# A change to a kernel

A Trainium2 kernel in raw Bass. Each change is traced through the code before it is run; then its result is given, and at the end why.

## The inputs

From the reference program:

~~~python
D_MODEL = 1024
BATCH = 1
SEQ = 256
DEPTH = 2
HEAD_DIM = 64
H_SB = 4
H_FOX = 4
H_MLA = 4
H_DIL = 4
N_HEADS_OUT = H_SB + H_FOX + H_MLA + H_DIL
D_MIX = N_HEADS_OUT * HEAD_DIM
Q_BLOCK = 128
ROPE_THETA = 10000.0
MLA_Q_LORA = 256
MLA_KV_LORA = 128
MLA_NOPE = 64
MLA_ROPE = 32
MLA_V = HEAD_DIM
DIL_BRANCHES = ((128, 1), (512, 4), (2048, 16))
N_BR = len(DIL_BRANCHES)
N_SB = 3 * H_SB * HEAD_DIM
N_FOX = 3 * H_FOX * HEAD_DIM + H_FOX
N_MLA = MLA_Q_LORA + MLA_KV_LORA + MLA_ROPE
N_DIL = 3 * N_BR * H_DIL * HEAD_DIM
N_IN = N_SB + N_FOX + N_MLA + N_DIL
N_GROUPS = 4
EXPERTS_PER_GROUP = 4
N_EXPERTS = N_GROUPS * EXPERTS_PER_GROUP
TOP_K = 2
D_EXPERT = 512
MOE_BLOCK = 256
LN_EPS = 1e-5
RMS_EPS = 1e-6
D_FF = ((8 * D_MODEL // 3 + 127) // 128) * 128
FFN_HALF = 0.5
N_SUB = 3
ML_HEADS = 4
ML_QK = D_MODEL // 2
ML_V = D_MODEL
ML_DK = ML_QK // ML_HEADS
ML_DV = ML_V // ML_HEADS
ML_CHUNK = 64
ML_IN = 2 * ML_QK + 2 * ML_V + 2 * ML_HEADS
MB_EXPAND = 2
MB_GROUPS = 4
def setup_inputs(seed=0):
    out = dict(first_inputs(seed))
    for name, value in second_inputs(seed + 1).items():
        if name != "x":
            out[name + "_2"] = value
    return out
def setup_inputs(seed=0):
    import zlib
    import numpy as np
    out = dict(_drawn_inputs(seed))
    spreads = {}
    factors = {'b_forget': 3.361,
     'g_cq': 7.152,
     'g_ckv': 5.346,
     'g_head': 4.293,
     'b_group': 8.0,
     'b_expert': 8.0,
     'mb_conv_b_2': 8.0,
     'mb_D_2': 3.714}
    for name, (base, spread) in spreads.items():
        noise = np.random.default_rng([zlib.crc32(name.encode()), seed]).standard_normal(out[name].shape)
        drawn = base * np.exp(spread * noise) if base else spread * noise
        out[name] = __import__('jax').numpy.asarray(drawn.astype(out[name].dtype))
    for name, factor in factors.items():
        out[name] = (out[name] * factor).astype(out[name].dtype)
    return out
~~~

## The kernel

This version passes the check below. Parts that the changes do not touch are left out, as marked.

~~~python
from contextlib import ExitStack, contextmanager
import numpy as np
import concourse.bass as bass
from concourse import mybir
F32 = mybir.dt.float32
F32R = mybir.dt.float32r
ALU = mybir.AluOpType
ACT = mybir.ActivationFunctionType
AX = mybir.AxisListType.X
P = 128
RAW = 3
SPLIT = 2
PIECE = 2048
# ... lines 14 to 18 left out
    def at(self, more=0, times=1, per=1):
        value = times * ((self.count + more) // per)
        for i, n in self.around:
            value = i * (n * times // per) + value
        return value
    def add(self, n=1):
        self.count += n
TALLIES = ("raw", "piece", "proj", "tr_act", "tr_dve", "turn", "row", "y", "mlp", "pe_step",
           "act_step", "dve_step", "head", "group", "gathered", "block", "even", "odd", "fixed", "chunk", "ada", "over", "root")
class Tallies:
    def __init__(self):
        self.raw, self.piece, self.proj = Tally(), Tally(), Tally()
        self.tr_act, self.tr_dve, self.turn, self.row = Tally(), Tally(), Tally(), Tally()
# ... lines 32 to 36 left out
        self.all = (self.raw, self.piece, self.proj, self.tr_act, self.tr_dve, self.turn, self.row,
# ... lines 38 to 42 left out
    def add(self, **more):
        for name, n in more.items():
            self.all[TALLIES.index(name)].add(n)
    @contextmanager
    def loop(self, engine, n, per):
        before = self.counts()
# ... lines 49 to 60 left out
def shape_constants(S):
# ... lines 62 to 82 left out
    return {
# ... lines 84 to 90 left out
        "c_slot": np.broadcast_to(np.arange(512, dtype=np.float32), (P, 512)).copy(),
        "c_row": expert_rows(),
        "c_weight": sublayer_weights(),
        "c_rank": np.broadcast_to(16.0 - np.arange(16, dtype=np.float32), (P, 16)).copy(),
# ... lines 95 to 101 left out
def build(nc, A, out):
    S, D = A["x"].shape[1:]
    L = A["w_in"].shape[0]
    NT = S // P
    KD = D // P
    E, FE = A["w1"].shape[1], A["w1"].shape[3]
    DFF = A["ffn_w1_2"].shape[3]
    HD = 64
    ALPHA = (2.0 * L) ** 0.25
    N_IN = A["w_in"].shape[2]
# ... lines 112 to 114 left out
    MB_DI, MB_G, MB_H = 2048, 4, 32
# ... lines 116 to 118 left out
    with ctx:
        def sb(name, shape):
            return ctx.enter_context(nc.sbuf_tensor(name, shape, F32))
        def sem(name):
            return ctx.enter_context(nc.semaphore(name))
        def at(name, shape, dtype, where):
            return nc.alloc_sbuf_tensor_at(name, shape, dtype, offset=where)
# ... lines 126 to 129 left out
        ring = sb("ring", [P, RAW, PIECE])
        ring_at = nc.sbuf_base - 4 * RAW * PIECE
        w_hi = ctx.enter_context(nc.sbuf_tensor("w_hi", [P, SPLIT, PIECE], F32R))
        w_lo = ctx.enter_context(nc.sbuf_tensor("w_lo", [P, SPLIT, PIECE], F32R))
        assert nc.sbuf_base == ring_at + 4 * (RAW + 2 * SPLIT) * PIECE
        X = sb("X", [P, NT, D])
        Y = sb("Y", [P, NT, D])
        proj_all, proj_at = region("proj", NT * N_IN)
        feat_all, feat_at = region("feat", 28 * S)
        wide, wide_at = region("wide", 4096)
        heads_all, heads_at = region("heads", 6 * 384)
        temp = sb("temp", [P, 3072])
        kv_all, kv_at = region("kv", NT * 512)
        kv = kv_all[:, :].rearrange("p (t n) -> p t n", t=NT)
        proj = proj_all[:, :].rearrange("p (t n) -> p t n", t=NT)
        feat = feat_all[:, :].rearrange("p (b s) -> p b s", s=S)
        heads = heads_all[:, :].rearrange("p (b n) -> p b n", n=384)
        K4 = 4 * KD * S
        XTh = at("XTh", [P, KD, S], F32R, wide_at)
        XTl = at("XTl", [P, KD, S], F32R, wide_at + K4)
# ... lines 150 to 161 left out
        moe_w = at("moe_w", [P, RAW + 2 * SPLIT, PIECE], F32, ring_at)
        fixed_w = [moe_w[:, 2 * k:2 * k + 2, :] for k in range(3)]
        fixed_w.append(proj_all[:, 4096:4096 + 2 * PIECE].rearrange("p (a n) -> p a n", a=2))
        over_w = [moe_w[:, 6, :], temp[:, 0:PIECE], heads_all[:, 0:PIECE]]
# ... lines 166 to 172 left out
        moe_y = temp[:, 2048:3072].rearrange("p (a n) -> p a n", n=512)
# ... lines 174 to 182 left out
        ident = sb("ident", [P, P])
# ... lines 184 to 201 left out
        conv_w = sb("conv_w", [P, 4, 24])
# ... lines 203 to 217 left out
        ps = ctx.enter_context(nc.psum_tensor("ps", [P, 8, 512], F32))
        w_router = temp[:, 0:L * KD * 20].rearrange("p (l k n) -> p l k n", l=L, k=KD)
# ... lines 220 to 229 left out
        piece_done = sem("piece_done")
# ... lines 231 to 233 left out
        proj_act = sem("proj_moved_by_act")
        proj_dve = sem("proj_moved_by_dve")
# ... lines 236 to 251 left out
        stored = sem("stored")
        scores_ready = sem("scores_ready")
        logits_ready = sem("logits_ready")
        probs_ready = sem("probs_ready")
        probs_turned = sem("probs_turned")
        probsT_ready = sem("probsT_ready")
        output_ready = sem("output_ready")
        output_used = sem("output_used")
        ada_added = sem("ada_added")
# ... lines 261 to 266 stand in the diff
        weights_ready = sem("weights_ready")
        state_out = sem("state_out")
        state_used = sem("state_used")
        ones_set = sem("ones_set")
        pick_ready = sem("pick_ready")
        xh_ready = sem("xh_ready")
        xl_ready = sem("xl_ready")
        slots_ready = sem("slots_ready")
        gather_to_act = sem("gathered_for_act")
# ... lines 276 to 325 left out
        def load_piece(sp, t, source):
            slot = t.raw.count % RAW
            blocks, n = source.shape[1:]
            sp.wait_ge(raw_used, t.raw.at(1))
            sp.dma_start(ring[:, slot, 0:blocks * n].rearrange("p (k n) -> p k n", n=n),
                         source).then_inc(raw_ready[slot], 16)
            t.add(raw=1)
        def blocks_of(w):
            return w.rearrange("(k p) n -> p k n", p=P)
        def raw_arrived(eng, t, ahead):
            i = t.raw.count + ahead
            eng.wait_ge(raw_ready[i % RAW], t.raw.at(RAW + ahead, 16, RAW))
        def split_scalar(act, t, n=PIECE, raw_ahead=0):
            raw_arrived(act, t, t.ahead + raw_ahead)
            act.wait_ge(piece_done, t.piece.at(1 + t.ahead))
            i = (t.piece.count + t.ahead) % SPLIT
            j = (t.raw.count + t.ahead + raw_ahead) % RAW
            nc.scalar.copy(w_hi[:, i, 0:n], ring[:, j, 0:n]).then_inc(hi_ready, 1)
            t.ahead += 1
        def split_vector(dve, t, n=PIECE, raw_ahead=0):
            dve.wait_ge(hi_ready, t.piece.at(1 + t.ahead))
            i = (t.piece.count + t.ahead) % SPLIT
            j = (t.raw.count + t.ahead + raw_ahead) % RAW
            nc.vector.tensor_tensor(w_lo[:, i, 0:n], ring[:, j, 0:n], w_hi[:, i, 0:n].bitcast(F32),
                                    ALU.subtract).then_inc(raw_used, 1)
            t.ahead += 1
        def used(t):
            t.add(raw=1, piece=1)
            t.ahead -= 1
        def split_arrived(pe, t, raw_ahead=0):
            pe.wait_ge(raw_used, t.raw.at(RAW + 1 + raw_ahead))
        def parts(t, n):
            i = t.piece.count % SPLIT
            b = PIECE // n
            return tuple(w[:, i, 0:b * n].rearrange("p (k n) -> p k n", n=n) for w in (w_hi, w_lo))
        def product(out, stat, moving, start, stop):
            (sh, sl), (mh, ml) = stat, moving
            nc.tensor.matmul(out, sh, mh, start=start, stop=False)
            nc.tensor.matmul(out, sh, ml, start=False, stop=False)
            return nc.tensor.matmul(out, sl, mh, start=False, stop=stop)
        def products_ready(eng, t, more=1):
            eng.wait_ge(piece_done, t.piece.at(more + SPLIT))
        KH = KD // 2
        x_lhs = lambda b, tt: (XTh[:, b, tt * P:(tt + 1) * P], XTl[:, b, tt * P:(tt + 1) * P])
        def project_sync(sp, t, w, c0, widths):
            for n in widths:
                for k0 in range(0, w.shape[0], KH * P):
# ... lines 373 to 379 stand in the diff
                for k in range(depth):
                    split_arrived(pe, t)
                    wh, wl = parts(t, n)
                    for tt in range(NT):
                        for b in range(KH):
                            last = product(ps[:, 2 * (j % 2) + tt, 0:n], lhs(k * KH + b, tt),
                                           (wh[:, b, :], wl[:, b, :]),
                                           start=(k == 0 and b == 0), stop=(k == depth - 1 and b == KH - 1))
# ... lines 388 to 397 stand in the diff
                    if k < depth - 1:
                        if sizes:
                            split(eng, t, sizes.pop(0))
                        t.add(piece=0)
                    else:
                        if sizes:
                            split(eng, t, sizes.pop(0))
                        eng.wait_ge(piece_done, t.piece.at(1 + SPLIT + k))
                        take(j, ps[:, 2 * (j % 2) + tt, 0:n]).then_inc(proj_act if tt == 0 else proj_dve, 1)
# ... lines 407 to 412 stand in the diff
        def to_proj(eng, tt, c0, widths):
            starts = [c0 + sum(widths[:j]) for j in range(len(widths))]
            def take(j, src):
                dst = proj[:, tt, starts[j]:starts[j] + widths[j]]
                if tt == 0:
                    return nc.scalar.copy(dst, src)
                return nc.vector.tensor_copy(dst, src)
            return take
        def transpose_tensor(pe, t, groups):
            for g, blocks in enumerate(groups):
# ... lines 423 to 427 left out
                for n, c, src in blocks:
                    last = nc.tensor.transpose(ps[0:n, bank, c:c + src.shape[0]], src, ident[:, :])
# ... lines 430 to 435 left out
        def transposed_move_scalar(act, t, groups):
            for g, moves in enumerate(groups):
                if g % 2 == 0:
                    act.wait_ge(tr_to_act, t.tr_act.at(1))
                    for dst, n, c0, c1, scale in moves:
                        if scale is None:
                            last = nc.scalar.copy(dst, ps[0:n, 4, c0:c1])
                        else:
                            last = nc.scalar.activation(dst, ps[0:n, 4, c0:c1], ACT.Copy, scale=scale)
# ... lines 445 to 448 left out
        def transposed_move_vector(dve, t, groups):
            for g, moves in enumerate(groups):
                if g % 2 == 1:
                    dve.wait_ge(tr_to_dve, t.tr_dve.at(1))
                    for dst, n, c0, c1, scale in moves:
                        if scale is None:
                            last = nc.vector.tensor_copy(dst, ps[0:n, 5, c0:c1])
                        else:
                            last = nc.vector.tensor_scalar(dst, ps[0:n, 5, c0:c1], scale, None, ALU.mult)
# ... lines 458 to 461 left out
        def transposed(eng, t):
            eng.wait_ge(tr_act, t.tr_act.at(1))
            eng.wait_ge(tr_dve, t.tr_dve.at(1))
        def pairs(src, dst, blocks, scale=None):
            reads, moves = [], []
            for b in range(0, blocks, 2):
# ... lines 468 to 470 left out
                moves.append([(dst(x), src(x, 0).shape[1], (x - b) * S, (x - b + 1) * S,
                               scale(x) if scale else None) for x in got])
            return reads, moves
        def turn_groups(src, high, low, blocks, scale=None):
            reads, moves = [], []
            for b in range(0, blocks, 2):
                got = [x for x in (b, b + 1) if x < blocks]
                reads.append([((x - b) * S + tt * P, src(x, tt)) for x in got for tt in range(NT)])
                if scale is None:
# ... lines 480 to 482 left out
                else:
                    moves.append([(high[:, x, :], low[:, x, :], (x - b) * S, (x - b + 1) * S, scale(x))
                                  for x in got])
            return reads, moves
        def x_groups(buf):
            return turn_groups(lambda b, tt: buf[:, tt, b * P:(b + 1) * P], XTh, XTl, KD)
        def turn_tensor(pe, t, groups):
            for g, blocks in enumerate(groups):
                pe.wait_ge(turned_lo, t.turn.at(1))
                for c, src in blocks:
                    last = nc.tensor.transpose(ps[:, 4 + g % 2, c:c + P], src, ident[:, :])
                last.then_inc(turned, 1)
                t.add(turn=1)
            pe.wait_ge(turned_lo, t.turn.at(2))
        def turn_scalar(act, t, groups):
            for g, moves in enumerate(groups):
                act.wait_ge(turned, t.turn.at(1))
                for high, low, c0, c1, scale in moves:
                    src = ps[:, 4 + g % 2, c0:c1]
                    if scale is None:
                        last = nc.scalar.copy(high, src)
                    else:
                        last = nc.scalar.activation(high, src, ACT.Copy, scale=scale)
                last.then_inc(turned_hi, 1)
                t.add(turn=1)
        def turn_vector(dve, t, groups):
            for g, moves in enumerate(groups):
                dve.wait_ge(turned_hi, t.turn.at(1))
                for high, low, c0, c1, scale in moves:
                    src = ps[:, 4 + g % 2, c0:c1]
                    if scale is None:
                        last = nc.vector.tensor_tensor(low, src, high.bitcast(F32), ALU.subtract)
                    else:
                        last = nc.vector.scalar_tensor_tensor(low, src, scale, high.bitcast(F32), ALU.mult,
                                                              ALU.subtract)
                last.then_inc(turned_lo, 1)
                t.add(turn=1)
        def row_tensor(pe, t, layer, r, bank):
# ... lines 521 to 523 left out
            for h in range(2):
                last = nc.tensor.matmul(ps[:, bank + h, :],
                                        ident[:, r:r + 1].to_broadcast([P, P]),
# ... lines 527 to 530 left out
        def rsqrt_scalar(act, t, n):
# ... lines 532 to 534 left out
            nc.scalar.activation(rs[:, 2, 0:n], rs[:, 1, 0:n], ACT.Exp, scale=-0.5).then_inc(act_did, 1)
# ... lines 536 to 562 left out
        def softplus_scalar(act, t, n):
            act.wait_ge(dve_did, t.dve_step.at(1))
            nc.scalar.activation(small[:, 1, 0:n], small[:, 3, 0:n], ACT.Exp, scale=-1.0)
# ... lines 566 to 600 left out
        def up_sync(sp, t, w, n):
            if n == 512:
                load_piece(sp, t, blocks_of(w[0:KH * P, :]))
                load_piece(sp, t, blocks_of(w[KH * P:D, :]))
            else:
                load_piece(sp, t, blocks_of(w))
        def mlp_up_tensor(pe, t, n):
            for m in range(2):
                k = n // 256
                for i in range(k):
                    split_arrived(pe, t)
                    wh, wl = parts(t, n)
                    if m == 0 and i == 0:
                        pe.wait_ge(h_ready, t.mlp.at(1))
                    for tt in range(NT):
                        for b in range(KD // k):
                            last = product(ps[:, 2 * m + tt, 0:n], x_lhs(i * (KD // k) + b, tt),
                                           (wh[:, b, :], wl[:, b, :]), start=(i == 0 and b == 0),
                                           stop=(i == k - 1 and b == KD // k - 1))
                    last.then_inc(piece_done, 1)
                    t.add(raw=1, piece=1)
        def mlp_turn_tensor(pe, t, n):
            pe.wait_ge(h_ready, t.mlp.at(2))
            pe.wait_ge(hT_ready, t.mlp.at(1))
            for b in range(n // P):
                for tt in range(NT):
                    c = (b % 2) * S + tt * P
                    last = nc.tensor.transpose(ps[:, 4 + b // 2, c:c + P],
                                               mlp_h[:, tt, b * P:(b + 1) * P], ident[:, :])
            last.then_inc(hT_psum, 1)
            t.add(mlp=1)
        def mlp_down_tensor(pe, t, n):
            pe.wait_ge(hT_ready, t.mlp.at(1))
            for h in range(2):
                split_arrived(pe, t)
                wh, wl = parts(t, 512)
                for tt in range(NT):
                    pe.wait_ge(y_used, t.y.at(0, 2) + (tt + 1))
                    for b in range(n // P):
                        s = slice(tt * P, (tt + 1) * P)
                        last = product(ps[:, 6 + tt, :], (hTh[:, b, s], hTl[:, b, s]),
                                       (wh[:, b, :], wl[:, b, :]), start=(b == 0), stop=(b == n // P - 1))
                    if tt == 0:
                        last.then_inc(y_ready, 1)
                last.then_inc(piece_done, 1)
                t.add(y=1, raw=1, piece=1)
        def silu_scalar(act, t, n):
            act.wait_ge(piece_done, t.piece.at(n // 256 + SPLIT))
            act.wait_ge(h_ready, t.mlp.at(1))
            nc.scalar.activation(mlp_silu[:, :, 0:n], ps[:, 0:2, 0:n], ACT.Silu).then_inc(silu_done, 1)
        def mlp_turn_scalar(act, t, n):
            act.wait_ge(hT_psum, t.mlp.at(1))
            w = n // P
            nc.scalar.copy(hTh[:, 0:w, :].rearrange("p b s -> p (b s)"),
                           ps[:, 4:4 + w // 2, :].rearrange("p b n -> p (b n)")).then_inc(hT_hi, 1)
            t.add(mlp=1)
        def h_vector(dve, t, n):
            dve.wait_ge(silu_done, t.mlp.at(1))
            dve.wait_ge(piece_done, t.piece.at(2 * (n // 256) + SPLIT))
# ... lines 660 to 668 left out
        def y_vector(dve, t, h, weight, piece):
            for tt in range(NT):
                if tt == 0:
                    dve.wait_ge(y_ready, t.y.at(1))
                else:
                    dve.wait_ge(piece_done, t.piece.at(piece + SPLIT))
# ... lines 675 to 681 left out
        ADA_IN_HEADS = 28
        def ada_sync(sp, t, l, first, last):
            w = A["ada_w_2"][l].rearrange("(p k) n -> p k n", k=KD)
            by_row = w.rearrange("p k (i h n) -> p k h i n", h=2, n=512)
            for i in range(first, last):
                g, k = i // KD, i % KD
                if g < 4:
                    load_piece(sp, t, by_row[:, k, g % 2, 4 * (g // 2):4 * (g // 2) + 4, :])
                else:
                    load_piece(sp, t, w[:, 2 * k:2 * k + 2, 8 * D:9 * D])
        def ada_tensor(pe, t, first, last):
            for i in range(first, last):
# ... lines 694 to 697 left out
                piece = ring[:, t.raw.count % RAW, :].rearrange("p (a n) -> p a n", n=512)
                for q in range(4):
# ... lines 700 to 706 left out
                    done_ = nc.tensor.matmul(ps[32 * j:32 * j + 32, 7, :], c_wide[:, feature, at_column:at_column + 32],
                                             piece[:, q, :], start=start, stop=stop)
                done_.then_inc(raw_used, 1)
                t.add(raw=1)
                if k == KD - 1 or i == ADA_PIECES - 1:
                    t.add(ada=1)
        def ada_vector(dve, t, l, g):
            behind = 0 if KD * (g + 1) <= ADA_IN_HEADS else 2
            dve.wait_ge(raw_used, t.raw.at(RAW + min(KD * (g + 1), ADA_PIECES) + behind))
            parts_ = [(slice(0, P), g % 2)] if g < 4 else [(slice(32, 64), 0), (slice(64, 96), 1)]
# ... lines 717 to 721 left out
        def stage_sync(sp, t, w1, w3, w2, n):
            up_sync(sp, t, w1, n)
            up_sync(sp, t, w3, n)
            load_piece(sp, t, blocks_of(w2[:, 0:512]))
            load_piece(sp, t, blocks_of(w2[:, 512:D]))
            t.add(mlp=1, y=2, piece=2 * (n // 256) + 2)
# ... lines 728 to 731 left out
        def stage_scalar(act, t):
            split_scalar(act, t)
            silu_scalar(act, t, 512)
            for _ in range(5):
                split_scalar(act, t)
            for _ in range(6):
                used(t)
            t.add(y=2)
            mlp_turn_scalar(act, t, 512)
        def stage_vector(dve, t, weight):
            mlp_turn_vector(dve, t, 512)
            split_vector(dve, t)
            split_vector(dve, t)
            split_vector(dve, t)
            h_vector(dve, t, 512)
            split_vector(dve, t)
            y_vector(dve, t, 0, weight, 5)
            split_vector(dve, t)
            y_vector(dve, t, 1, weight, 6)
            split_vector(dve, t)
            for _ in range(6):
                used(t)
            t.add(mlp=1)
        STAGE = tuple(dict(raw=6, piece=6, mlp=1, y=2).get(n, 0) for n in TALLIES)
        def mlp_sync(sp, t, n, rest, w1, w3, w2, w1r, w3r, w2r):
            up_sync(sp, t, w1(0), 512)
            up_sync(sp, t, w3(0), 512)
            t.add(mlp=1, piece=4)
# ... lines 760 to 762 left out
            load_piece(sp, t, blocks_of(w2r[:, 0:512]))
            load_piece(sp, t, blocks_of(w2r[:, 512:D]))
            t.add(y=2, piece=2)
# ... lines 766 to 775 left out
        def mlp_scalar(act, t, n, rest):
            split_scalar(act, t)
# ... lines 778 to 828 left out
        def expert_sync(sp, t, l):
            sp.wait_ge(raw_used, t.raw.at(RAW))
            sp.dma_start(kv_all[:, 0:512], A["c_slot"]).then_inc(slots_ready, 16)
            sp.wait_ge(piece_done, t.piece.at(SPLIT))
# ... lines 833 to 859 left out
        def mod_pool(pool, o, c):
# ... lines 861 to 875 left out
            elif o == 2:
                pool.dma_start(mod_bias[here], mod_part(A["ada_b_2"], l, s)).then_inc(mod_in, 16)
# ... lines 878 to 933 left out
        def expert_tensor(pe, t):
# ... lines 935 to 965 left out
            def turn(f):
                pe.wait_ge(moe_h_done, t.fixed.at(f + 1))
                for q in range(2):
                    last = nc.tensor.transpose(ps[:, 4, (f % 2) * 256 + q * P:(f % 2) * 256 + (q + 1) * P],
                                               moe_h[:, f % 2, :].rearrange("p (c q) -> p q c", q=2)[:, q, :],
                                               ident[:, :])
                last.then_inc(moe_turned, 1)
# ... lines 973 to 1047 left out
        def expert_scalar(act, t):
            for _ in GROUPS:
                n = 64 * N_OVER if _ == 2 else 512
                for i in range(4):
                    act.wait_ge(gather_to_act, t.gathered.at(i + 1))
                    nc.scalar.copy(XG[_][:, 2 * i, 0:n], ps[:, 2, 0:n]).then_inc(gather_act, 1)
                t.add(group=1, gathered=4)
            def silu(f):
                act.wait_ge(up_done, t.fixed.at(f + 1))
                if f >= 2:
                    act.wait_ge(moe_h_done, t.fixed.at(f - 1))
                nc.scalar.activation(moe_silu[:, f % 2, :], ps[:, f % 2, 0:256], ACT.Silu).then_inc(moe_silu_done, 1)
            def store(f):
# ... lines 1061 to 1063 left out
                nc.scalar.copy(moe_y[:, f % 2, :], ps[:, 6 + f % 2, :]).then_inc(y_moved, 1)
# ... lines 1065 to 1068 left out
            def over_silu_(o):
# ... lines 1070 to 1072 left out
                nc.scalar.activation(over_silu[:, :], ps[:, 2, 0:256], ACT.Silu).then_inc(over_silu_done, 1)
            def over_store(o):
# ... lines 1075 to 1077 left out
                nc.scalar.copy(over_y, ps[:, 5, :]).then_inc(over_y_moved, 1)
# ... lines 1079 to 1094 left out
        def expert_vector(dve, t, l, first, second):
# ... lines 1096 to 1107 left out
            def move(g):
                n = 64 * N_OVER if GROUPS[g] == 2 else 512
                for i in range(4):
                    dve.wait_ge(gather_to_dve, t.gathered.at(4 * g + i + 1))
                    nc.vector.tensor_copy(XG[GROUPS[g]][:, 2 * i + 1, 0:n], ps[:, 3, 0:n]).then_inc(gather_dve, 1)
# ... lines 1113 to 1191 left out
        def attention_prepare_tensor(pe, t):
# ... lines 1193 to 1197 left out
            pe.wait_ge(raw_used, t.raw.at(RAW + 2))
# ... lines 1199 to 1210 left out
            for j, (b0, nb, n) in enumerate(((0, 2, 384), (2, 1, 512))):
                wh, wl = parts(t, n)
# ... lines 1213 to 1217 left out
                last.then_inc(piece_done, 1)
# ... lines 1219 to 1225 left out
        def attention_prepare_scalar(act, t, l):
# ... lines 1227 to 1244 left out
            for dst, n in ((q_mla[:, 0, :], 384), (kv[:, 0, :], 512)):
                products_ready(act, t)
                nc.scalar.copy(dst, ps[:, 0 if n == 384 else 2, 0:n]).then_inc(proj_act, 1)
# ... lines 1248 to 1269 left out
        def attention_prepare_vector(dve, t, l):
# ... lines 1271 to 1310 left out
            for dst, n in ((q_mla[:, 1, :], 384), (kv[:, 1, :], 512)):
                products_ready(dve, t)
                nc.vector.tensor_copy(dst, ps[:, 1 if n == 384 else 3, 0:n]).then_inc(proj_dve, 1)
# ... lines 1314 to 1412 left out
        def softmax_heads_tensor(pe, t):
# ... lines 1414 to 1435 left out
            def turn(i):
                pe.wait_ge(probs_ready, t.head.at(i + 1))
                if i >= 2:
                    pe.wait_ge(probsT_ready, t.head.at(i - 1))
                for c in range(3):
                    last = nc.tensor.transpose(ps[:, 2 + i % 2, c * P:(c + 1) * P],
                                               probs(i)[:, c * P:(c + 1) * P], ident[:, :])
                last.then_inc(probs_turned, 1)
# ... lines 1444 to 1459 left out
        def softmax_heads_scalar(act, t):
# ... lines 1461 to 1468 left out
            def move(i):
                act.wait_ge(probs_turned, t.head.at(i + 1))
                if i >= 2:
                    act.wait_ge(output_ready, t.head.at(i - 1))
                nc.scalar.copy(probsT(i), ps[:, 2 + i % 2, 0:384]).then_inc(probsT_ready, 1)
# ... lines 1474 to 1484 left out
                nc.vector.scalar_tensor_tensor(logits(i), ps[:, scores_bank(i), 0:384], HEADS[i]["scale"],
                                               masks[:, HEADS[i]["mask"], :], ALU.mult, ALU.add)
# ... lines 1487 to 1514 left out
        def attention_finish_tensor(pe, t, l):
            pe.wait_ge(raw_used, t.raw.at(RAW + 2))
# ... lines 1517 to 1523 left out
        def attention_finish_scalar(act, t, l):
# ... lines 1525 to 1533 left out
            nc.scalar.activation(temp[:, 0:2048], wide[:, 0:2048], ACT.Square).then_inc(act_did, 1)
# ... lines 1535 to 1538 left out
            def take(j, src):
                return nc.scalar.copy(Y[:, 0, j * 512:(j + 1) * 512], src)
            project_move(act, t, split_scalar, 0, OUT, take)
        def attention_finish_vector(dve, t, l):
            m, total = lse[:, 3, :], lse[:, 4, :]
            t.add(raw=ADA_IN_HEADS)
            dve.wait_ge(raw_used, t.raw.at(RAW))
# ... lines 1546 to 1592 left out
            def take(j, src):
                s = slice(j * 512, (j + 1) * 512)
                return nc.vector.scalar_tensor_tensor(Y[:, 1, s], X[:, 1, s], ALPHA, src, ALU.mult, ALU.add)
# ... lines 1596 to 1619 left out
        def route_scalar(act, t):
            turn_scalar(act, t, x_groups(X)[1])
            nc.scalar.copy(Xh[:, :, :, :], X[:, :, :].rearrange("p t (f j) -> p t j f", j=KD)).then_inc(xh_ready, 1)
# ... lines 1623 to 1762 left out
        def first_layer_sync(sp, t, l):
            sp.wait_ge(down_done, t.fixed.at(1))
            attention_sync(sp, t, l)
            t.add(piece=24)
# ... lines 1767 to 1797 left out
        carried = temp[:, 0:NT * D].rearrange("p (t d) -> p t d", t=NT)
        def squares_scalar(act, buf, tt, at):
            nc.scalar.activation(temp[:, 2 * D:3 * D], buf[:, tt, :], ACT.Square, accum_out=small[:, 7, at:at + 1])
# ... lines 1801 to 1831 left out
        def before_tensor(pe, t, n):
            projected(pe, t)
            for g in range(4):
                tt, b0 = g // 2, 4 * (g % 2)
                pe.wait_ge(y_new, 2 * n + tt + 1)
                for i in range(4):
                    last = nc.tensor.transpose(ps[:, 4 + g, i * P:(i + 1) * P],
                                               Y[:, tt, (b0 + i) * P:(b0 + i + 1) * P], ident[:, :])
                last.then_inc(turned, 1)
                t.add(turn=1)
            pe.wait_ge(turned_lo, t.turn.at(2))
        def before_scalar(act, t, n):
# ... lines 1844 to 1849 left out
            if n == 0:
                split_scalar(act, t)
            split_scalar(act, t)
            for g in range(4):
                tt, b0 = g // 2, 4 * (g % 2)
                act.wait_ge(turned, t.turn.at(1))
                nc.scalar.copy(XTh[:, b0:b0 + 4, tt * P:(tt + 1) * P],
                               ps[:, 4 + g, :].rearrange("p (b s) -> p b s", s=P)).then_inc(turned_hi, 1)
                t.add(turn=1)
        def before_vector(dve, t, n, clear):
# ... lines 1860 to 1867 left out
            split_vector(dve, t)
            for g in range(4):
                tt, b0 = g // 2, 4 * (g % 2)
                at = (slice(None), slice(b0, b0 + 4), slice(tt * P, (tt + 1) * P))
                dve.wait_ge(turned_hi, t.turn.at(1))
                TT(XTl[at], ps[:, 4 + g, :].rearrange("p (b s) -> p b s", s=P), XTh[at].bitcast(F32),
                   ALU.subtract).then_inc(turned_lo, 1)
                t.add(turn=1)
            split_vector(dve, t)
# ... lines 1877 to 1879 left out
        def after_scalar(act, t, n, ffn):
            for tt in range(NT):
# ... lines 1882 to 1885 left out
                else:
                    act.wait_ge(proj_dve, t.proj.at(1))
                squares_scalar(act, Y, tt, tt)
            if n + 1 < len(SECOND):
                split_scalar(act, t)
# ... lines 1891 to 1901 left out
        def ffn_sync(sp, t, l, f):
            w1, w3, w2 = A["ffn_w1_2"][l, f], A["ffn_w3_2"][l, f], A["ffn_w2_2"][l, f]
# ... lines 1904 to 1914 left out
        def to_buffer(buf, tt, widths):
            starts = [sum(widths[:j]) for j in range(len(widths))]
            def take(j, src):
                dst = buf[:, tt, starts[j]:starts[j] + widths[j]]
                return nc.scalar.copy(dst, src) if tt == 0 else nc.vector.tensor_copy(dst, src)
            return take
        def qk_blocks():
            src = lambda b, tt: mlp_proj[:, tt, b * P:(b + 1) * P]
            reads, _ = pairs(src, lambda b: feat[:, b, :], 8)
            return reads, [[(feat[:, b:b + 2, :].rearrange("p b s -> p (b s)"), P, 0, 2 * S, None)]
# ... lines 1925 to 1928 left out
        def mlstm_sync(sp, t):
            project_sync(sp, t, A["ml_w_in_2"][0], 0, ML_W)
            project_sync(sp, t, A["ml_w_out_2"][0], 0, OUT)
        def mlstm_tensor(pe, t):
            project_tensor(pe, t, x_lhs, ML_W)
            projected(pe, t)
# ... lines 1935 to 1943 left out
            for tt in range(NT):
                last = nc.tensor.transpose(ps[0:4, 1, tt * P:(tt + 1) * P], a_tok[:, 4 * tt:4 * tt + 4], ident[:, :])
# ... lines 1946 to 1948 left out
            for h in range(ML_HEADS):
                q, k = feat[:, h, :], feat[:, 4 + h, :]
                pick = ident[0:4, h:h + 1].to_broadcast([4, P])
# ... lines 1952 to 1957 left out
                for c in range(3):
                    last = nc.tensor.transpose(ps[:, 2, c * P:(c + 1) * P], heads[:, 2, c * P:(c + 1) * P],
                                               ident[:, :])
# ... lines 1961 to 1970 left out
            project_tensor(pe, t, o_lhs, OUT)
        def mlstm_scalar(act, t):
            project_move(act, t, split_scalar, 0, ML_W, to_buffer(mlp_proj, 0, ML_W))
            project_first(act, t, split_scalar, OUT)
# ... lines 1975 to 1977 left out
            for h in range(ML_HEADS):
# ... lines 1979 to 1985 left out
                nc.scalar.copy(heads[:, 4, :], ps[:, 2, 0:384]).then_inc(act_did, 1)
                t.add(pe_step=3, act_step=2, dve_step=3)
            projected(act, t)
# ... lines 1989 to 1991 left out
            nc.scalar.activation(temp[:, 0:2 * D], wide[:, 0:2 * D], ACT.Square)
# ... lines 1993 to 1996 left out
            project_move(act, t, split_scalar, 0, OUT, lambda j, src: nc.scalar.copy(Y[:, 0, j * 512:(j + 1) * 512], src))
        def mlstm_vector(dve, t):
            project_move(dve, t, split_vector, 1, ML_W, to_buffer(mlp_proj, 1, ML_W))
            project_first(dve, t, split_vector, OUT)
            projected(dve, t)
# ... lines 2002 to 2053 left out
            nc.vector.tensor_reduce(small[:, 7, 0:8], temp[:, 0:2 * D].rearrange("p (n d) -> p n d", d=ML_DV),
# ... lines 2055 to 2057 left out
                                    ALU.add).then_inc(mean_ready, 1)
            root_arrived(dve, t)
            w3 = wide[:, 0:2 * D].rearrange("p (n d) -> p n d", d=ML_DV)
            TT(w3, w3, rs[:, 2, 0:8].unsqueeze(2).to_broadcast([P, 8, ML_DV]), ALU.mult)
            dve.drain().then_inc(dve_did, 1)
            t.add(act_step=1, dve_step=2)
            TT(ml_out, ml_out, mlp_proj[:, :, 2 * ML_QK + ML_V:ML_GATE], ALU.mult)
            dve.drain().then_inc(dve_did, 1)
            turn_vector(dve, t, ml_blocks()[1])
# ... lines 2067 to 2077 stand in the diff
        def xs_blocks():
            reads, moves = [], []
            for tt in range(NT):
                for b in range(0, 16, 4):
                    reads.append([(P, i * P, feat[:, b + i, tt * P:(tt + 1) * P]) for i in range(4)])
                    moves.append([(xs[:, tt, b * P:(b + 4) * P], P, 0, 512, None)])
            return reads, moves
        def mb_blocks():
# ... lines 2086 to 2114 stand in the diff
            projected(pe, t)
            for g in range(MB_G):
                Bg, Cg = feat[:, 16 + g, :], feat[:, 20 + g, :]
                nc.tensor.matmul(ps[:, g, 0:S], Bg[:, 0:P], Cg, start=True, stop=True)
                last = nc.tensor.matmul(ps[:, g, S:384], Bg[:, P:S], Cg[:, P:S], start=True, stop=True)
            last.then_inc(pe_did, 1)
            pe.wait_ge(dve_did, t.dve_step.at(3))
            pe.wait_ge(mid_loaded, 16)
            dA = tok32(dtA)
# ... lines 2124 to 2133 left out
            def row(h):
                if h >= 4:
                    pe.wait_ge(decay_ready, h - 3)
                nc.tensor.matmul(ps[:, h % 4, 0:S], ident[0:32, h:h + 1].to_broadcast([32, P]),
# ... lines 2138 to 2144 left out
            for h in range(3):
                row(h)
            for h in range(MB_H):
                if h + 3 < MB_H:
                    row(h + 3)
                output(h)
            t.add(act_step=2, dve_step=3, root=1)
            pe.wait_ge(dve_did, t.dve_step.at())
# ... lines 2153 to 2172 stand in the diff
            act.drain()
            nc.scalar.activation(A_log, A_log, ACT.Exp).then_inc(act_did, 1)
            t.add(pe_step=2, act_step=1, dve_step=3)
            for h in range(MB_H):
                act.wait_ge(decay_ready, h + 1)
                if h >= 2:
                    act.wait_ge(weights_ready, h - 1)
                nc.scalar.activation(heads[:, 2 + h % 2, :], heads[:, h % 2, :], ACT.Exp).then_inc(decays, 1)
            act.wait_ge(dve_did, t.dve_step.at(1))
            for i in range(NT):
                for g in range(4):
                    last = nc.scalar.activation(temp[:, 0:512], xs[:, i, g * 512:(g + 1) * 512], ACT.Square,
                                                accum_out=small[:, 7, 4 * i + g:4 * i + g + 1])
                    act.drain()
            act.drain().then_inc(act_did, 1)
            t.add(act_step=2, dve_step=3, root=1)
            act.drain().then_inc(act_did, 1)
            turn_scalar(act, t, mb_blocks()[1])
            project_move(act, t, split_scalar, 0, OUT,
# ... lines 2192 to 2217 stand in the diff
            TT(tok32(small[:, 0, :]), tok32(dt_tok), dt_bias.unsqueeze(1).to_broadcast([P, NT, 32]), ALU.add)
            dve.drain()
            softplus_vector(dve, t, 64)
            t.add(act_step=1)
            dve.wait_ge(act_did, t.act_step.at())
            nc.vector.tensor_copy(dt_tok, small[:, 5, :])
            STT(tok32(dtA), tok32(small[:, 5, :]), -1.0, A_log.unsqueeze(1).to_broadcast([P, NT, 32]),
                ALU.mult, ALU.mult).then_inc(dve_did, 1)
# ... lines 2226 to 2233 left out
            am, dts = tok32(a_mid), tok32(dt_tok)
# ... lines 2235 to 2242 left out
            def weights(h):
# ... lines 2244 to 2246 left out
                for st, (c0, c1) in enumerate(((0, S), (S, 384))):
                    last = STT(heads[:, 4 + h % 2, c0:c1], heads[:, 2 + h % 2, c0:c1], dts[:, st, h:h + 1],
                               bc[:, h // (MB_H // MB_G), c0:c1], ALU.mult, ALU.mult)
# ... lines 2250 to 2264 left out
            TT(xs, xs, mb_z, ALU.mult)
# ... lines 2266 to 2277 left out
            project_move(dve, t, split_vector, 1, OUT,
                         lambda j, src: nc.vector.tensor_copy(Y[:, 1, j * 512:(j + 1) * 512], src), depth=4)
            projected(dve, t)
        def loads():
            a = A
# ... lines 2283 to 2300 left out
            for j in range(4):
                out.append((conv_w[:, j, :], a["mb_conv_w_2"][0, j].rearrange("(b p) -> p b", p=P)))
# ... lines 2303 to 2331 left out
        def _(pool):
# ... lines 2333 to 2349 left out
            pool.dma_start(mid[:, :, :], A["c_mid"]).then_inc(mid_loaded, 16)
            sublayers_pool(pool)
        @block.tensor
        def _(pe):
            t = Tallies()
            pe.sem_inc(piece_done, SPLIT)
# ... lines 2356 to 2371 left out
        def _(act):
            t = Tallies()
            act.dma_start(X[:, :, :], A["x"][0].rearrange("(t p) d -> p t d", p=P)).then_inc(x_loaded, 16)
            act.dma_start(ident[:, :], A["c_ident"]).then_inc(ident_loaded, 16)
            act.dma_start(c_feat[:, :], A["c_2"][0].rearrange("(p j) -> p j", j=KD)).then_inc(c_loaded, 16)
            for s in (proj_act, tr_act):
# ... lines 2378 to 2381 left out
            nc.scalar.activation(c_wide[:, :, 31], c_feat[:, :], ACT.Silu)
# ... lines 2383 to 2397 left out
        def _(dve):
            t = Tallies()
            for s, n in ((proj_dve, 1), (tr_dve, 1), (row_used, 1), (ada_added, 1), (h_ready, 1), (hT_ready, 1),
# ... lines 2401 to 2419 left out
def kernel(**inputs):
# ... lines 2421 to 2425 left out
    A = {name: nc.dram_tensor(f"in_{name}", a.shape, F32, kind="ExternalInput").ap()
         for name, a in arrays.items()}
    out = nc.dram_tensor("out", inputs["x"].shape, F32, kind="ExternalOutput").ap()
    build(nc, A, out)
    result = run_bass_kernel_spmd(nc, [{f"in_{name}": a for name, a in arrays.items()}], core_ids=[0])
    return result.results[0]["out"]
~~~

## The check

Each version is built for the chip and then run in the instruction-level simulator with its race detector on. The run must end, and the outputs must be finite and agree with the reference within bounds. A version can fail by a data race, a semaphore race, a deadlock, NaN or inf, wrong values, a read of memory that it has not written, or a refusal by the build. The simulator fills memory that was never written with NaN and refuses most reads of bytes that still belong to an earlier tile.

## Change 1, to the kernel above

~~~diff
--- before.py
+++ after.py
@@ -261,6 +261,8 @@
         mid_loaded = sem("mid_loaded")
         conv_read = sem("conv_read")
         conv_done = sem("conv_done")
+        conv_turned = sem("conv_turned")
+        conv_first = sem("conv_first")
         decay_row = sem("decay_row")
         decay_ready = sem("decay_ready")
         decays = sem("decays")
@@ -373,7 +375,7 @@
                     load_piece(sp, t, blocks_of(w[k0:k0 + KH * P, c0:c0 + n]))
                 c0 += n
                 t.add(proj=1)
-        def project_tensor(pe, t, lhs, widths, depth=2):
+        def project_tensor(pe, t, lhs, widths, depth=2, behind=None):
             for j, n in enumerate(widths):
                 pe.wait_ge(proj_act, t.proj.at(1 if j == 0 else 0))
                 pe.wait_ge(proj_dve, t.proj.at(1 if j == 0 else 0))
@@ -388,10 +390,12 @@
                     last.then_inc(piece_done, 1)
                     t.add(raw=1, piece=1)
                 t.add(proj=1)
+                if behind:
+                    behind(j)
         def project_first(eng, t, split, widths):
             for _ in range(2):
                 split(eng, t, KH * widths[0])
-        def project_move(eng, t, split, tt, widths, take, depth=2):
+        def project_move(eng, t, split, tt, widths, take, depth=2, behind=None):
             sizes = [KH * n for n in widths for _ in range(depth)][t.ahead:]
             for j, n in enumerate(widths):
                 for k in range(depth):
@@ -407,6 +411,8 @@
                 for k in range(depth):
                     used(t)
                 t.add(proj=1)
+                if behind:
+                    behind(j)
         def projected(eng, t):
             eng.wait_ge(proj_act, t.proj.at(1))
             eng.wait_ge(proj_dve, t.proj.at(1))
@@ -2067,11 +2073,13 @@
             project_move(dve, t, split_vector, 1, OUT, lambda j, src: nc.vector.tensor_copy(Y[:, 1, j * 512:(j + 1) * 512], src))
             projected(dve, t)
         MB_CB = 24
-        Z_W = [512] * 4
+        XBC = 6
+        Z_W = [512] * 4 + [512] * XBC + [32]
         mb_z = flat[:, 0:NT * MB_DI].rearrange("p (t n) -> p t n", t=NT)
         xs = wide[:, :].rearrange("p (t n) -> p t n", t=NT)
         bc = temp[:, 0:4 * 384].rearrange("p (g n) -> p g n", n=384)
-        conv_acc = temp[:, 1536:3072].rearrange("p (a n) -> p a n", n=S)
+        conv_acc = temp[:, 0:2048].rearrange("p (a n) -> p a n", n=S)
+        xbc = heads_all[:, 0:2048].rearrange("p (a t n) -> p a t n", a=2, t=NT)
         dt_tok, dtA, a_mid = (small[:, 8 + i, :] for i in range(3))
         dt_bias, A_log, D_skip = (mb_head[:, i, :] for i in range(3))
         tok32 = lambda a: a.rearrange("p (t h) -> p t h", t=NT)
@@ -2086,29 +2094,25 @@
             return turn_groups(lambda b, tt: xs[:, tt, b * P:(b + 1) * P], MTh, MTl, 16,
                                lambda b: mb_norm[:, b:b + 1])
         def mamba_sync(sp, t):
-            w = A["mb_w_in_2"][0]
-            project_sync(sp, t, w, 0, Z_W)
-            for j in range(MB_CB // 2):
-                load_piece(sp, t, blocks_of(w[:, MB_DI + j * 256:MB_DI + (j + 1) * 256]))
-            project_sync(sp, t, w, 2 * MB_DI + 2 * MB_G * P, [32])
+            project_sync(sp, t, A["mb_w_in_2"][0], 0, Z_W)
             project_sync(sp, t, A["mb_w_out_2"][0], 0, OUT)
+        def xbc_source(c, i):
+            return ps[:, 4 + 2 * (c % 2) + i // 2, (i % 2) * S:(i % 2 + 1) * S]
         def mamba_tensor(pe, t):
-            project_tensor(pe, t, x_lhs, Z_W)
-            projected(pe, t)
-            for j in range(MB_CB // 2):
-                if j >= 4:
-                    pe.wait_ge(conv_read, 2 * (j - 3))
-                split_arrived(pe, t)
-                wh, wl = parts(t, 256)
-                for i in range(2):
-                    s = slice(i * P, (i + 1) * P)
-                    for b in range(KD):
-                        last = product(ps[:, j % 4, i * S:(i + 1) * S], (wh[:, b, s], wl[:, b, s]),
-                                       (XTh[:, b, :], XTl[:, b, :]), start=(b == 0), stop=(b == KD - 1))
-                last.then_inc(piece_done, 1)
-                t.add(raw=1, piece=1)
-            pe.wait_ge(conv_read, MB_CB)
-            project_tensor(pe, t, x_lhs, [32])
+            def turn(j):
+                c = j - 5
+                if c < 0:
+                    return
+                pe.wait_ge(proj_act, t.proj.at())
+                pe.wait_ge(proj_dve, t.proj.at())
+                if c >= 2:
+                    pe.wait_ge(conv_read, 4 * (c - 1))
+                for i in range(4):
+                    for tt in range(NT):
+                        last = nc.tensor.transpose(xbc_source(c, i)[:, tt * P:(tt + 1) * P],
+                                                   xbc[:, c % 2, tt, i * P:(i + 1) * P], ident[:, :])
+                last.then_inc(conv_turned, 1)
+            project_tensor(pe, t, x_lhs, Z_W, behind=turn)
             pe.wait_ge(conv_done, MB_CB)
             transpose_tensor(pe, t, xs_blocks()[0])
             transposed(pe, t)
@@ -2153,20 +2157,41 @@
             turn_tensor(pe, t, mb_blocks()[0])
             m_lhs = lambda b, tt: (MTh[:, b, tt * P:(tt + 1) * P], MTl[:, b, tt * P:(tt + 1) * P])
             project_tensor(pe, t, m_lhs, OUT, depth=4)
+        def mamba_take(eng, tt):
+            move = nc.scalar.copy if tt == 0 else nc.vector.tensor_copy
+            def take(j, src):
+                c = j - 4
+                if c < 0:
+                    return move(mb_z[:, tt, j * 512:(j + 1) * 512], src)
+                if c == XBC:
+                    return move(tok32(dt_tok)[:, tt, :], src)
+                if c >= 2:
+                    eng.wait_ge(conv_turned, c - 1)
+                return move(xbc[:, c % 2, tt, :], src)
+            return take
         def mamba_scalar(act, t):
-            project_move(act, t, split_scalar, 0, Z_W, to_buffer(mb_z, 0, Z_W))
-            split_scalar(act, t)
-            split_scalar(act, t)
-            for j in range(MB_CB // 2):
-                split_scalar(act, t, PIECE if j < MB_CB // 2 - 2 else KH * 32)
-                for b in (2 * j, 2 * j + 1):
+            def silu(c):
+                for b in range(4 * c, 4 * c + 4):
                     act.wait_ge(conv_read, b + 1)
-                    nc.scalar.activation(feat[:, b, :], conv_acc[:, b % 6, :], ACT.Silu,
+                    nc.scalar.activation(feat[:, b, :], conv_acc[:, b % 8, :], ACT.Silu,
                                          bias=conv_b[:, b:b + 1]).then_inc(conv_done, 1)
-                used(t)
+            def first_tap(j):
+                c = j - 5
+                if c < 0:
+                    return
+                act.wait_ge(conv_turned, c + 1)
+                if c >= 2:
+                    act.wait_ge(conv_done, 4 * (c - 1))
+                for i in range(4):
+                    b = 4 * c + i
+                    nc.scalar.activation(conv_acc[:, b % 8, :], xbc_source(c, i), ACT.Copy,
+                                         scale=conv_w[:, 3, b:b + 1]).then_inc(conv_first, 1)
+                if c > 0:
+                    silu(c - 1)
+            project_move(act, t, split_scalar, 0, Z_W, mamba_take(act, 0), behind=first_tap)
+            silu(XBC - 1)
             projected(act, t)
             nc.scalar.activation(mb_z, mb_z, ACT.Silu)
-            project_move(act, t, split_scalar, 0, [32], lambda j, src: nc.scalar.copy(tok32(dt_tok)[:, 0, :], src))
             project_first(act, t, split_scalar, OUT)
             transposed_move_scalar(act, t, xs_blocks()[1])
             softplus_scalar(act, t, 64)
@@ -2192,26 +2217,23 @@
                          lambda j, src: nc.scalar.copy(Y[:, 0, j * 512:(j + 1) * 512], src), depth=4)
         def mamba_vector(dve, t):
             TT, STT = nc.vector.tensor_tensor, nc.vector.scalar_tensor_tensor
-            project_move(dve, t, split_vector, 1, Z_W, to_buffer(mb_z, 1, Z_W))
-            split_vector(dve, t)
-            split_vector(dve, t)
-            for j in range(MB_CB // 2):
-                split_vector(dve, t, PIECE if j < MB_CB // 2 - 2 else KH * 32)
-                products_ready(dve, t)
-                for i in range(2):
-                    b = 2 * j + i
-                    src = ps[:, j % 4, i * S:(i + 1) * S]
-                    acc = conv_acc[:, b % 6, :]
-                    if b >= 6:
-                        dve.wait_ge(conv_done, b - 5)
-                    nc.vector.tensor_scalar(acc, src, conv_w[:, 3, b:b + 1], None, ALU.mult)
+            def conv(j):
+                c = j - 5
+                if c < 0:
+                    return
+                dve.wait_ge(conv_turned, c + 1)
+                for i in range(4):
+                    b = 4 * c + i
+                    src, acc = xbc_source(c, i), conv_acc[:, b % 8, :]
+                    if i % 2 == 0:
+                        dve.wait_ge(conv_first, b + 2)
                     for d in (1, 2, 3):
-                        dve.drain()
+                        if d > 1:
+                            dve.drain()
                         last = STT(acc[:, d:S], src[:, 0:S - d], conv_w[:, 3 - d, b:b + 1], acc[:, d:S],
                                    ALU.mult, ALU.add)
                     last.then_inc(conv_read, 1)
-                used(t)
-            project_move(dve, t, split_vector, 1, [32], lambda j, src: nc.vector.tensor_copy(tok32(dt_tok)[:, 1, :], src))
+            project_move(dve, t, split_vector, 1, Z_W, mamba_take(dve, 1), behind=conv)
             projected(dve, t)
             project_first(dve, t, split_vector, OUT)
             transposed_move_vector(dve, t, xs_blocks()[1])
~~~

### Trace

1. The hunks in order:
 - Semaphores `conv_turned` and `conv_first` are added.
 - `project_tensor` and `project_move` gain `behind(j)`, called after `t.add(proj=1)`.
 - `Z_W` grows to 4 z widths, 6 xBC widths and `[32]`. `conv_acc` moves to `temp[:, 0:2048]` (8 slots of 256). `xbc` is new on `heads_all[:, 0:2048]`.
 - `mamba_sync` becomes one `project_sync` over `Z_W`.
 - `mamba_tensor` projects xBC token-major in banks 0-3 and transposes it into banks 4-7.
 - `mamba_take` is new. ACT does the first tap and SiLU.
 - DVE does taps 1-3 in `conv`. The separate `[32]` projections go.

2. Columns and pieces. Is the weight covered in the same order? The widths sum to 10*512 + 32 = 5152. z is 0..2047, xBC 2048..5119, and dt starts at 5120, the old `2 * MB_DI + 2 * MB_G * P`. Pieces: 11 widths * 2 halves = 22, against 8 + 12 + 2 = 22 before, so raw and piece tallies end where they did. `proj` rises by 11 instead of 5, on SP, PE, ACT and DVE alike, through `t.add(proj=1)`. Split sizes are `KH * 512` = 2048 and `KH * 32` = 128. The list drops `t.ahead` entries, so the pieces split in `before_*` are accounted for. No mismatch.

3. RAW on `xbc`: does the transpose read moved data? `proj_act` and `proj_dve` begin at 1 (the DVE list prints `(proj_dve, 1)`). With base B, after project j the count is B+j+1, and `pe.wait_ge(proj_act, t.proj.at())` needs 1 + B + j increments, so moves 0..j-1 are complete. For j=5, c=0, the data come from move j=4, which is included. For j=7, c=2, from move 6. For j=10, c=5, from move 9. Both token halves are covered by the two waits.

4. WAR on `xbc`. Move j=6 (c=2) writes slot 0 after `eng.wait_ge(conv_turned, c - 1)` = 1, which is turn c=0, the previous reader of slot 0. Move 9 (c=5) waits for 4, turn c=3. `last.then_inc(conv_turned, 1)` sits on the eighth transpose, and the Trainium skill states for TensorE that matmuls complete in program order. Closed. Later writers of `heads` on DVE come after its own `conv_turned` wait for 6.

5. PSUM 4-7. c=0 uses banks 4,5; c=1 uses 6,7; c=2 returns to 4,5 after `conv_read >= 4`, c=5 after 16. Do ACT's reads also precede the overwrite? DVE's `conv_read` for a pair follows `conv_first` for that pair, which ACT raises on completing its reads, so yes. Before chunk 0, `before_tensor` used banks 4-7 and waits for `turned_lo` to `t.turn.at(2)`, the last DVE read. Afterwards `xs_blocks` transposes banks 4,5 behind `conv_done >= 24`, which is after all `conv_read`. Closed.

6. Collision of ACT and DVE within a bank. The Trainium skill (PSUM) says even two reads by different engines on one bank and quadrant collide, wherever in the bank. Blocks i=0,1 lie in one bank and i=2,3 in the next. DVE waits `conv_first >= b + 2` at i=0 (4c+2) and i=2 (4c+4), so ACT has finished both halves of a bank before DVE enters it. A wait of b+1 would have collided; b+2 does not. ACT's next chunk is in the other pair, whose DVE readers ended before PE wrote it. The projection banks 0-3 are divided by `tt` as before, and move reads precede reuse two widths on.

7. `conv_acc`. Chunk c uses slots 4*(c%2)..+3. Chunk 2's first tap overwrites chunk 0's after `conv_done >= 4`; chunk 5's after 16, chunk 3's SiLUs. SiLU itself waits `conv_read`, so DVE is finished too. RAW into DVE: tap 1 has no drain in front, but its `acc` came from ACT under `conv_first`; taps 2 and 3 keep `dve.drain()`. The scalar `conv_w[:, 3, b:b+1]` is the same last tap, and `acc[:, d:S] += src[:, 0:S-d] * w[3-d]` is unchanged. Every slot is wholly written by tap 0 first.

8. Overlap of `conv_acc` with `bc` and `carried`. `bc` is `temp[:, 0:1536]`; its source products follow PE's `conv_done >= 24`, so all accumulator reads are past. Its copy stands in left-out lines. Is `carried` live? The old `bc` and `temp[:, 0:512]` squares already overwrite that area inside mamba, and mLSTM writes `temp[:, 0:2 * D]`, so nothing held there survives a mixer. Its uses on DVE before mamba lie ahead of DVE's first `proj_dve` increment, which reaches ACT through PE and `conv_turned`.

9. Could `heads` be live at the start? mLSTM uses it only inside its own body, and ACT and DVE write `xbc` only after the fifth projection. Aliases in the left-out lines cannot be checked; no printed reader in this interval names it.

10. Legality of the first tap. `nc.scalar.activation(..., ACT.Copy, scale=conv_w[:, 3, b:b+1])` takes a [128,1] operand; the Trainium skill (ScalarE) gives scale as an immediate or a per-partition pointer, and `turn_scalar` uses exactly this with `mb_norm`. Is `conv_w` loaded for ACT? Its load wait is not printed; DVE read it before this change with no wait inside mamba, so a wait sits earlier on DVE, and `proj_dve` to PE to `conv_turned` carries it to ACT. Transposes are fp32 SBUF to PSUM with `ident`, and [128,128] outputs stay inside a 256-column half.

11. Deadlock.
 - Loop j=5: ACT and DVE split the j=6 pieces (two ahead), move 5, then ACT waits `conv_turned >= 1`. PE, after project 5, needs only moves 0..4, so turn 0 runs.
 - ACT raises `conv_first` to 4, DVE raises `conv_read` to 4.
 - Loop j=6: ACT first-taps chunk 1 before `silu(0)`, which waits `conv_read` 1..4 from `conv(5)`, already released.
 - j=7: PE waits `conv_read >= 4`, available; ACT's `conv_done >= 4` was raised by itself at j=6.
 - j=10: turn 5 waits 16, and DVE's `conv(8)` gives it. ACT does taps for chunk 5, then `silu(4)`, then `silu(XBC - 1)` waits 24. DVE's `conv(10)` waits only `conv_first` 22 and 24, raised before that. PE gets `conv_done` 24.

 No cycle.

12. Remaining moved reads. `dt_tok` is now written by move j=10 on each engine; DVE's `projected(dve, t)` waits both before `TT(...)`. `mb_z` SiLU follows `projected(act, t)`. PE's scores in banks 0-3 follow `projected(pe, t)`. XT (in `wide`) is last read by project 10, before `xs` moves. Each semaphore has one incrementing engine, so no wait can be met by a foreign increment.

13. The riskiest new access is DVE reading banks that ACT also reads; it is closed by `dve.wait_ge(conv_first, b + 2)`. No fault was found. What remains is aliasing in left-out definitions and pool work. The forecast is that the version passes.

Verdict before the run: it passes the check (chance of passing: 88 in 100).

### Result

The version passed the check. It also gave the right result on a Trainium2 chip.

## Why change 1 passed

A near version failed with a data race:

~~~text
PsumBankConflict: PSUM bank conflict (core 0): DVE READ(ps) and the earlier Activation READ(ps) both use PSUM bank 4, partitions 0-31, and nothing orders them: the earlier instruction is Activation instruction #747 and engine DVE is only synchronized with Activation instructions through #746.
Prior Instruction I-9989 : ACT Activation out=[dt.float32@temp_set+256:[[3072, 128], [1, 256]]] in=[dt.float32@ps_set+2304:[[4096, 128], [1, 256]], 0, dt.float32@conv_w_set+73:[[96, 128], [1, 1]], 0] func=ActivationFunctionType.Copy  update:S[conv_first]++1
[cut]
~~~

From that version to this one:

~~~diff
--- before.py
+++ after.py
@@ -2181,4 +2181,6 @@
                     return
                 act.wait_ge(conv_turned, c + 1)
+                if c >= 2:
+                    act.wait_ge(conv_done, 4 * (c - 1))
                 for i in range(4):
                     b = 4 * c + i
@@ -2224,5 +2226,6 @@
                     b = 4 * c + i
                     src, acc = xbc_source(c, i), conv_acc[:, b % 8, :]
-                    dve.wait_ge(conv_first, b + 1)
+                    if i % 2 == 0:
+                        dve.wait_ge(conv_first, b + 2)
                     for d in (1, 2, 3):
                         if d > 1:
~~~

The place where it could most easily have broken is the pair of 256-column blocks that share one PSUM bank. `xbc_source` puts i=0,1 in one bank and i=2,3 in the next. ACT now reads both blocks for the first tap while DVE reads them for taps 1 to 3.

The near version waited `conv_first, b + 1`, so DVE entered the bank after ACT's first block only. Its message shows this: ACT #747 reads `ps_set+2304`, which is bank 4 (2304 = 4*512 + 256, the second half), with scale `conv_w_set+73` = 3*24 + 1, so b = 1. DVE was synchronized only through #746, likely the b = 0 tap, and DVE's own read is likely block 0.

The rule comes from the message and from the Trainium skill's PSUM page: two engines on one bank and quadrant conflict, reads against reads included. `if i % 2 == 0: dve.wait_ge(conv_first, b + 2)` makes ACT finish both blocks first. In the other direction, `conv_read >= 4 * (c - 1)` holds PE back before the banks are refilled.

The other differing line, `act.wait_ge(conv_done, 4 * (c - 1))`, orders ACT's rewrite of a `conv_acc` slot after its own SiLU read; the message does not show what its absence alone does (not run).

The trace in hindsight. The forecast was right. Step 6 decided it: it worked out the shared bank and said "A wait of b+1 would have collided", which the near run confirms. Recounting the widths (5152), the 22 pieces, the `proj_act` thresholds and the `conv_turned`, `conv_read` and `conv_first` values agrees with the code. Two sentences say too much, without harm to the forecast. Step 11 says that DVE's `conv(10)` "waits only `conv_first` 22 and 24", but it also waits for `conv_turned` 6, which PE raises at turn 5 once `conv_read` is 16, so there is still no cycle. Step 12's "Each semaphore has one incrementing engine" holds for `conv_turned`, `conv_first`, `conv_read` and `conv_done`, but not for `raw_used`, which DVE raises in `split_vector` and PE raises in `ada_tensor`.

Step 8 on `temp` and step 9 on `heads` rested partly on left-out lines, and step 10 inferred the unprinted load wait for `conv_w`. The pass settles these for the simulator, and the separate chip run gave the right result.

To carry over. When a change gives a second engine a read of a PSUM tile, check the waits by bank and quadrant rather than by block: a wait for one block alone does not suffice where the other engine also reads a second block in the same bank and quadrant and nothing orders that read against this engine's.
